# A change to a kernel

A Trainium2 kernel in raw Bass. Each change is traced through the code before it is run; then its result is given, and at the end why.

## The inputs

From the reference program:

~~~python
D_MODEL = 1024
BATCH = 1
SEQ = 512
DEPTH = 1
DSA_PATTERNS = ((128, 1), (512, 4), (2048, 16))
DSA_GROUPS = 3
DSA_HEADS = 8
DSA_HEAD_DIM = 64
DSA_WIDTH = DSA_HEADS * DSA_HEAD_DIM
DSA_BLOCK = 128
ROPE_THETA = 10000.0
GDN_HEADS = 8
GDN_KEY_DIM = 64
GDN_VAL_DIM = 64
GDN_K_WIDTH = GDN_HEADS * GDN_KEY_DIM
GDN_V_WIDTH = GDN_HEADS * GDN_VAL_DIM
GDN_CONV = 4
GDN_CHUNK = 64
NORM_EPS = 1e-6
IN_SIZES = (
    DSA_GROUPS * 3 * DSA_WIDTH,
    DSA_WIDTH,
    2 * GDN_K_WIDTH + GDN_V_WIDTH,
    GDN_V_WIDTH,
    GDN_HEADS,
    GDN_HEADS,
    D_MODEL,
    D_MODEL,
)
IN_WIDTH = sum(IN_SIZES)
GRID_W = 64
CTX_LEN = 256
HEAD_DIM = D_MODEL // 16
A_HEADS = 4
B_HEADS = 4
C_HEADS = 8
A_WIDTH = A_HEADS * HEAD_DIM
B_WIDTH = B_HEADS * HEAD_DIM
C_WIDTH = C_HEADS * HEAD_DIM
MIX_WIDTH = A_WIDTH + B_WIDTH + C_WIDTH
HGRN_CHUNK = 16
HGRN_F_FLOOR = 1e-20
RWKV_W_RANK = 64
RWKV_A_RANK = 64
RWKV_G_RANK = 128
RWKV_LN_EPS = 64e-5
NA_WIN_ROWS = 8
NA_WIN_COLS = 16
def setup_inputs(seed=0):
    out = dict(first_inputs(seed))
    for name, value in second_inputs(seed + 1).items():
        if name != "x":
            out[name + "_2"] = value
    return out
def setup_inputs(seed=0):
    import zlib
    import numpy as np
    out = dict(_drawn_inputs(seed))
    spreads = {}
    factors = {'gdn_norm_w': 3.034,
     'ctx_2': 13.748,
     'norm1_gain_2': 8.0,
     'norm2_gain_2': 37.808,
     'b_ada_2': 2.973,
     'hgrn_gn_gain_2': 64.0,
     'rwkv_w_up_2': 30.384,
     'rwkv_a0_2': 8.0,
     'rwkv_kk_scale_2': 200.0,
     'rwkv_k_a_2': 8.0,
     'rwkv_ln_gain_2': 200.0,
     'rwkv_ln_bias_2': 200.0,
     'na_q_gain_2': 64.0,
     'na_k_gain_2': 64.0,
     'na_rpb_2': 200.0,
     'b_router_group_2': 64.0,
     'b_router_expert_2': 64.0,
     'c_ctx_2': 6.438,
     'rwkv_w0_2': 8.0}
    for name, (base, spread) in spreads.items():
        noise = np.random.default_rng([zlib.crc32(name.encode()), seed]).standard_normal(out[name].shape)
        drawn = base * np.exp(spread * noise) if base else spread * noise
        out[name] = jnp.asarray(drawn.astype(out[name].dtype))
    for name, factor in factors.items():
        out[name] = (out[name] * factor).astype(out[name].dtype)
    return out
~~~

## The kernel

This version passes the check below. Parts that the changes do not touch are left out, as marked.

~~~python
import math
from contextlib import ExitStack
import numpy as np
import concourse.bass as bass
from concourse import mybir
F32 = mybir.dt.float32
ALU = mybir.AluOpType
ACT = mybir.ActivationFunctionType
AX = mybir.AxisListType
P = 128
S = 512
CTX = 256
T2 = CTX + S
D = 1024
KD = D // P
TT = S // P
TC = T2 // P
CT = CTX // P
HD = 64
N_EXP = 32
N_GRP = 4
EPG = N_EXP // N_GRP
D_EXP = 512
# ... lines 24 to 34 left out
        self.eng, self.sem, self.n = eng, sem, 0
# ... lines 36 to 54 left out
        s.sem = dict(zip(names, self.handles))
# ... lines 56 to 64 left out
class Program:
    def __init__(self, sems, **engines):
        self.sems, self.engines = list(sems), engines
def in_turn(*parts, over=None, start=0.0):
    total = over or start + sum(share for share, prog in parts)
    spans, at = [], start
# ... lines 71 to 92 left out
    spans, at = [], 0.0
# ... lines 94 to 108 left out
        self.ring, self.tiles, self.at, self.extra = ring, tiles, 0, None
        self.slot = [g % (self.N + 1) if g < wider else (g - wider) % self.N for g in range(len(tiles))]
        self.before = [max((b for b in range(g) if self.slot[b] == self.slot[g]), default=None) for g in range(len(tiles))]
# ... lines 112 to 137 left out
class Pairs:
    SEMS = ["halved", "folded", "prod", "copied", "added"]
    def __init__(self, nc, K, at, source, folds, banks, plain=0, ready=None):
        self.nc, self.K, self.at, self.source, self.folds, self.banks, self.plain, self.ready = nc, K, at, source, folds, banks, plain, ready
# ... lines 142 to 148 left out
    def halve(eng, ns, sem, x, y, done=0):
# ... lines 150 to 161 left out
    def fold(self, eng, ns, sem, q):
# ... lines 163 to 166 left out
        done, old, again = 4 * self.before(q), 5 * (self.before(q) - 1), q > self.plain
# ... lines 168 to 189 left out
    def multiply(self, eng, sem, q, halved=(0, 0, 0, 0)):
# ... lines 191 to 208 left out
        folded, prod, copied, added = 4 * self.before(q), 5 * self.before(q), self.copies(q), 3 * self.before(q)
# ... lines 210 to 214 left out
        sums = lambda i: lambda k: self.folds[:, i, k * P:(k + 1) * P]
# ... lines 216 to 228 left out
            eng.wait_ge(sem["added"], added)
# ... lines 230 to 247 left out
        eng.wait_ge(sem["added"], added + 2)
        product("X", own(1, 1), diffs(3), False).then_inc(used, 1)
    def part(self, eng, sem, q, i):
        at, prod = self.at(q), 5 * self.before(q)
# ... lines 252 to 254 left out
        at, prod, copied = self.at(q), 5 * self.before(q), self.copies(q)
# ... lines 256 to 258 left out
    def copy(self, eng, sem, q, i, raw, shape=None, unit=1):
# ... lines 260 to 267 left out
    def add(self, eng, sem, q, i, raw, shape=None, unit=1):
# ... lines 269 to 272 left out
        self.nc.vector.tensor_tensor(to, ps, to, ALU.add).then_inc(sem["added"], 1)
# ... lines 274 to 285 left out
            eng.wait_ge(sem["added"], 3 * self.before(q) + 3 - i)
# ... lines 287 to 291 left out
        at, i, g = min(waiting)
        waiting.remove((at, i, g))
        after = next(g, None)
# ... lines 295 to 322 left out
def projection(nc, K, h, tiles, banks, emptied=None, free=None, by_vector=False):
    n, first, ws = len(tiles), K.stream.take(len(tiles)), K.stream
    def place(t, out):
        bank, at, width = out[0], out[1], out[2]
# ... lines 327 to 388 left out
                sync.dma_start(to, of).then_inc(st.sem["loaded"], 16)
            sync.wait_ge(st.sem["loaded"], 16 * len(pairs))
def first_norm(nc, K, x, h, cos, sin, scratch, pieces, consts, late, sums):
    n = len(pieces)
    rate, acc, square = scratch[:, 0], scratch[:, 1], scratch[:, 2:4]
# ... lines 394 to 397 left out
        for i, (to, of) in enumerate(pieces):
# ... lines 399 to 402 left out
        for to, of in ((cos, consts["cos1"]), (sin, consts["sin1"])):
# ... lines 404 to 406 left out
        for to, of in late:
# ... lines 408 to 417 left out
                eng.wait_ge(sem["added"], k - 2)
            nc.scalar.activation(acc if k == 0 else square[:, k % 2], x[:, k], ACT.Square).then_inc(sem["squared"], 1)
        eng.wait_ge(sem["vecs"], 16)
        eng.wait_ge(sem["summed"], 1)
        nc.scalar.activation(rate, K.psum[:, sums], ACT.Ln, scale=1.0 / D, bias=K.eps).then_inc(sem["rooted"], 1)
        eng.wait_ge(sem["rooted"], 1)
        nc.scalar.activation(rate, rate, ACT.Exp, scale=-0.5).then_inc(sem["rooted"], 1)
# ... lines 425 to 427 left out
        eng.wait_ge(sem["added"], KD - 1)
# ... lines 429 to 433 left out
            eng.wait_ge(sem["squared"], k + 1)
# ... lines 435 to 437 left out
                    eng.wait_ge(sem["added"], k - 1)
                nc.vector.tensor_tensor(acc, acc, square[:, k % 2], ALU.add).then_inc(sem["added"], 1)
        eng.wait_ge(sem["tables"], 32)
        eng.wait_ge(sem["rooted"], 2)
# ... lines 442 to 449 left out
def roots(nc, eng, sem, K, bank, n_tok, slot, done):
    rstd = K.rstd[:, slot, :n_tok]
    nc.scalar.activation(rstd, K.psum[:, bank, :n_tok], ACT.Ln, scale=1.0 / D, bias=K.eps).then_inc(sem["rooted"], 1)
    eng.wait_ge(sem["rooted"], done + 1)
    nc.scalar.activation(rstd, rstd, ACT.Exp, scale=-0.5).then_inc(sem["rooted"], 1)
# ... lines 455 to 462 left out
                eng.wait_ge(sem["loaded"], 16)
            if k >= 2:
                eng.wait_ge(sem["used"], k - 1)
            nc.scalar.activation(square[:, k % 2], ctx[:, k], ACT.Square).then_inc(sem["squared"], 1)
# ... lines 467 to 472 left out
            eng.wait_ge(sem["squared"], k + 1)
# ... lines 474 to 479 left out
                eng.wait_ge(sem["loaded"], 16)
                eng.wait_ge(sem["rooted"], 2)
            link(nc.vector.scalar_tensor_tensor(out(k), ctx[:, k], gain[:, k:k + 1], K.rstd[:, 1, :CTX], ALU.mult, ALU.mult))
            nc.vector.tensor_scalar(out(k), out(k), shift[:, k:k + 1], None, ALU.add)
    return Program(["loaded", "squared", "used", "rooted", "v"], sync=sync, scalar=scalar, tensor=tensor, vector=vector)
# ... lines 485 to 488 left out
        nc.scalar.activation(r1, K.psum[:, sums[0]], ACT.Ln, scale=1.0 / D, bias=K.eps).then_inc(sem["rooted"], 1)
        eng.wait_ge(sem["rooted"], 1)
        nc.scalar.activation(r1, r1, ACT.Exp, scale=-0.5).then_inc(sem["rooted"], 1)
        eng.wait_ge(sem["scaled"], 1)
        nc.scalar.activation(r12, r12, ACT.Ln, scale=1.0 / D, bias=K.eps).then_inc(sem["rooted"], 1)
        eng.wait_ge(sem["rooted"], 3)
        nc.scalar.activation(r12, r12, ACT.Exp, scale=-0.5).then_inc(sem["rooted"], 1)
# ... lines 496 to 502 left out
        eng.wait_ge(sem["rooted"], 2)
        link(nc.vector.tensor_tensor(r12, r1, r1, ALU.mult))
        nc.vector.tensor_tensor(r12, r12, K.psum[:, sums[1]], ALU.mult).then_inc(sem["scaled"], 1)
        eng.wait_ge(sem["rooted"], 4)
# ... lines 507 to 516 left out
    bank = lambda g: (0, 2, 3, 5)[g % NB]
# ... lines 518 to 553 left out
def roped(nc, K, h, out, cos, sin, diffs, folds, raws, banks):
    n, quarter, ws = 12, HD // 2, K.stream
    first = ws.take(2 * n)
    two = Pairs(nc, K, lambda q: first + 2 * q, lambda q: (h, diffs), folds, banks, plain=1, ready=K.weighted)
    raw = lambda q: lambda i: raws[:, 2 * (q % 2) + i]
# ... lines 559 to 621 left out
def values(nc, K, h, v, z, banks, diffs, folds):
# ... lines 623 to 625 left out
    two = Pairs(nc, K, lambda q: first + n + 2 * q, lambda q: (h, diffs), folds, banks)
    raw = lambda q: lambda i: z[:, 2 * q + i]
# ... lines 628 to 680 left out
def rope(nc, K, tiles, n, cos, sin, banks, regrouped, loads):
    nb, nt = len(banks), len(tiles)
    same = lambda x: x
    grouped = lambda x: x.rearrange("p (c r n) -> p c r n", c=NA_BLOCKS, n=NA_COLS)
    def sync(eng, sem):
        yield 0.0
        for to, of in loads:
            eng.dma_start(to, of).then_inc(sem["loaded"], 16)
# ... lines 689 to 694 left out
    def vector(eng, sem):
        for t, x in enumerate(tiles):
            yield (t + 0.5) / nt
            if t == 0:
                eng.wait_ge(sem["loaded"], 16 * len(loads))
            eng.wait_ge(sem["rotated"], t + 1)
            own, of_tables = (grouped, by_column) if t < regrouped else (same, same)
            nc.vector.tensor_tensor(own(K.tmp[:, t % 2, :n]), own(K.psum[:, banks[t % nb], :n]), of_tables(sin), ALU.mult).then_inc(sem["read"], 1)
# ... lines 703 to 706 left out
    return Program(["loaded", "rotated", "read", "scaled"], sync=sync, tensor=tensor, vector=vector)
def attention(nc, K, items, ready, s_sb, pt_sb, stat, take, sbanks, tbanks, mbank):
    pairs = [(items[i], items[i + 1]) for i in range(0, len(items), 2)]
    n_pairs, nseg = len(pairs), len(items[0].segs)
    top = stat[:, 0:4 * nseg].rearrange("p (s h g) -> p s h g", s=2, h=2)
    at = 4 * nseg
# ... lines 713 to 722 left out
    def tensor(eng, sem):
# ... lines 724 to 743 left out
        def mix(p):
# ... lines 745 to 748 left out
            if p >= 1:
                eng.wait_ge(sem["taken"], p)
# ... lines 751 to 758 left out
            m.then_inc(sem["mixed"], 1)
# ... lines 760 to 775 left out
    def vector(eng, sem):
# ... lines 777 to 793 left out
        def invert(p):
            eng.wait_ge(sem["exped"], 2 * p + 2)
            if p >= 2:
                eng.wait_ge(sem["mixed"], p - 1)
            nc.vector.reciprocal(inv[:, p % 2], den[:, p % 2]).then_inc(sem["inverse"], 1)
        def take_pair(p):
            eng.wait_ge(sem["mixed"], p + 1)
            take(p, K.psum[:, mbank, :P], K.psum[:, mbank, P:2 * P], link).then_inc(sem["taken"], 1)
        def copy_side(p, side):
            for c, (par, j0, n, who) in enumerate(chunks_of[p], first[p]):
                if who == 1 and par == side:
                    eng.wait_ge(sem["turned"], c + 1)
                    if p >= 2:
                        eng.wait_ge(sem["mixed"], p - 1)
# ... lines 808 to 822 left out
    def scalar(eng, sem):
        for p in range(n_pairs + 1):
            yield (p + 0.7) / steps
            if p >= 1:
                for c, (par, j0, n, who) in enumerate(chunks_of[p - 1], first[p - 1]):
                    if who == 0:
                        eng.wait_ge(sem["turned"], c + 1)
                        if p >= 3:
                            eng.wait_ge(sem["mixed"], p - 2)
                        nc.scalar.activation(pt_sb[:, (p - 1) % 2, par, j0 * P:(j0 + n) * P], K.psum[:, tbanks[c % 2], :n * P], ACT.Copy).then_inc(sem["copied_act"], 1)
# ... lines 833 to 843 left out
def dilated_attention(nc, K, sb, qk, v, window, causal, far, stat, gated):
# ... lines 845 to 852 left out
    with Stage(nc, "dsa", "scored", "masked", "lowered", "exped", "turned", "copied_act", "copied_dve", "mixed", "taken") as st:
        sem = st.sem
# ... lines 855 to 857 left out
        def _(pe):
# ... lines 859 to 880 left out
            def mix(u):
                m, which, t = units[u]
                copied(pe, u)
                if u >= 2:
                    pe.wait_ge(sem["taken"], u - 1)
# ... lines 886 to 891 left out
                ins.then_inc(sem["mixed"], 1)
# ... lines 893 to 900 left out
        def _(dve):
# ... lines 902 to 916 left out
            for u in range(n_units + 3):
                if u < n_units:
                    mask(u)
                if 2 <= u < n_units + 2 and u % 2:
                    dve.wait_ge(sem["turned"], u - 1)
                    if u >= 4:
                        dve.wait_ge(sem["mixed"], u - 3)
                    nc.vector.tensor_copy(pt_sb[:, (u - 2) % 2].rearrange("p j n -> p (j n)"), K.psum[:, 4 + (u - 2) % 2]).then_inc(sem["copied_dve"], 1)
                if u >= 3:
                    m, which, t = units[u - 3]
                    dve.wait_ge(sem["mixed"], u - 2)
                    to = gated[:, m, t * P:(t + 1) * P] if which == 0 else far[:, m, t]
                    nc.vector.tensor_copy(to, K.psum[:, 6 + (u - 3) % 2, :P]).then_inc(sem["taken"], 1)
        @st.block.scalar
        def _(act):
            act.preload_act_table_set(LOG_EXP)
            for u in range(n_units + 2):
# ... lines 934 to 941 left out
                if u >= 2 and u % 2 == 0:
                    act.wait_ge(sem["turned"], u - 1)
                    if u >= 4:
                        act.wait_ge(sem["mixed"], u - 3)
                    w, last = u - 2, keys(u - 2) * P
# ... lines 947 to 950 left out
def dilated_join(nc, K, z, order, far, stat, far_stat, gated, banks):
    low, den = stat[:, 0], stat[:, 1]
    cols = lambda x: x.rearrange("p t h -> p (t h)")
    def tensor(eng, sem):
# ... lines 955 to 961 left out
        for m in range(4):
# ... lines 963 to 967 left out
            for which in range(2):
                for t in range(TT):
                    for par in range(2):
                        weight = stat[:, 0, which, t, 2 * m + par:2 * m + par + 1]
                        ins = nc.tensor.matmul(K.psum[par * HD:(par + 1) * HD, banks[2 * (m % 2) + which], t * P:(t + 1) * P],
                                               weight.broadcast_to([P, HD]), K.ident, start=True, stop=True)
# ... lines 974 to 980 left out
    def vector(eng, sem):
# ... lines 982 to 986 left out
        near, both = cols(low[:, 0]), cols(low[:, 1])
# ... lines 988 to 999 left out
        for m in range(4):
            yield 0.48 + 0.14 * m
            eng.wait_ge(sem["spread"], m + 1)
            tmp = K.tmp[:, m % 2]
            nc.vector.tensor_tensor(gated[:, m], gated[:, m], K.psum[:, banks[2 * (m % 2)]], ALU.mult)
            nc.vector.tensor_tensor(tmp.rearrange("p (i a) -> p i a", a=TT), natural(far[:, m]),
                                    K.psum[:, banks[2 * (m % 2) + 1]].rearrange("p (i a) -> p i a", a=TT), ALU.mult).then_inc(sem["joined"], 1)
            eng.wait_ge(sem["joined"], m + 1)
            link(nc.vector.tensor_tensor(gated[:, m], gated[:, m], tmp, ALU.add))
# ... lines 1009 to 1011 left out
def first_block(nc, K, a, x1):
    top = ExitStack()
    def sb(name, shape, stack=top):
        return stack.enter_context(nc.sbuf_tensor(name, shape, F32))
    h = sb("h1", [P, KD, S])
    K.stream.extra = sb("wring4", [P, KD * P])[:]
    K.gdn_gain = sb("gdn_gain", [P, S])
    held = ExitStack()
    def hold(name, shape):
        return held.enter_context(nc.sbuf_tensor(name, shape, F32, side="right"))
# ... lines 1022 to 1026 left out
    with ExitStack() as ph:
        qk, v = sb("qk", [P, 24, S], ph), sb("v", [P, 3, TT, S], ph)
        with ExitStack() as ph2:
            cos, sin = K.rstd[:, 0], K.rstd[:, 1]
# ... lines 1031 to 1047 left out
def second_buffers(nc, K):
    def sb(name, shape):
        return nc.alloc_sbuf_tensor(name, shape, F32, side="right")
    K.vecs2, K.rows2, K.reset = sb("vecs2", [P, N_VECS2]), sb("rows2", [P, 768]), sb("reset", [P, T2])
    at = 0
# ... lines 1053 to 1056 left out
    K.cond, K.b_ada, K.norm1, K.norm2 = take(16), take(48), take(8), take(8)
    K.hlb, K.mu, K.rw, K.na_gain, K.desc, K.eps_ln = take(8), take(9), take(18), take(2), take(8), take(1)
    K.count, K.one_row = take(SLOTS), take(N_EXP)
    K.mod, K.gains = sb("mod", [P, 48, 2]), sb("gains", [P, 3, KD])
def second_inputs(nc, K):
    K.far, K.inputs = ExitStack(), ExitStack()
    K.nqkv = [K.far.enter_context(nc.sbuf_tensor(n, shape, F32, side="right"))
              for n, shape in (("n_q", [P, 4, S]), ("n_k", [P, 4, T2]), ("n_v", [P, NCH, 512]))]
    K.h2 = K.inputs.enter_context(nc.sbuf_tensor("h2", [P, KD, T2], F32, side="right"))
# ... lines 1066 to 1070 left out
        at = 0.0
# ... lines 1072 to 1100 left out
def merge_stage(nc, K, a, h, x1, spare, gatedB, merged):
    ph = ExitStack()
    def sb(name, shape):
        return ph.enter_context(nc.sbuf_tensor(name, shape, F32))
# ... lines 1105 to 1107 left out
    after = {}
# ... lines 1109 to 1113 left out
    two = Pairs(nc, K, lambda q: first + 2 * q, lambda q: sources[q % 2], sb("m_folds", [P, 4, KD // 2 * P]), range(4), plain=1)
    raw = lambda q: lambda i: spare[:, 2 * (q % 2) + i]
    banks = 4
    with Stage(nc, "merge", "gated", "taken", "v", *two.SEMS, *[f"ada{j}" for j in range(ADA_SLOTS)],
               "vecs", "zero", "silud", "used", "adapted", "turned", "modded") as st:
        sem = st.sem
# ... lines 1120 to 1140 left out
        def _(pe):
# ... lines 1142 to 1154 left out
            def turn(g):
# ... lines 1156 to 1158 left out
                for q in range(4):
                    m = nc.tensor.transpose(K.psum[:, banks + 1, q * P:(q + 1) * P], out[:, g % 2, q * P:(q + 1) * P], K.ident[:])
# ... lines 1161 to 1170 left out
        def _(act):
# ... lines 1172 to 1174 left out
            def gate(q, i):
                two.whole(act, sem, q, i)
                nc.scalar.activation(raw(q)(i), raw(q)(i), ACT.Sigmoid).then_inc(sem["gated"], 1)
            for q in range(KD):
                for i in range(4):
                    if q >= 2 and (i < 2 or q < two.plain and i == 2):
                        act.wait_ge(sem["taken"], 2 * (q // 2 - 1) + i + 1)
# ... lines 1182 to 1184 left out
                    two.copy(act, sem, q, i, raw(q))
                for part in after.get(2 * q, []) + after.get(2 * q + 1, []):
                    if part % ADA_PARTS == ADA_PARTS - 1:
# ... lines 1188 to 1191 left out
                        nc.scalar.activation(out[:, g % 2], K.psum[:, banks], ACT.Copy).then_inc(sem["adapted"], 1)
# ... lines 1193 to 1199 left out
        def _(dve):
# ... lines 1201 to 1211 left out
            for q in range(KD):
                for i in range(3):
                    two.add(dve, sem, q, i, raw(q))
                if q % 2:
                    for i in range(2):
                        up, x = raw(q)(i), 2 * (q // 2) + i
                        two.whole(dve, sem, q, i)
                        dve.wait_ge(sem["gated"], x + 1)
                        link(nc.vector.tensor_tensor(up, up, raw(q - 1)(i), ALU.mult))
                        nc.vector.tensor_tensor(merged[:, x], merged[:, x], up, ALU.add).then_inc(sem["taken"], 1)
# ... lines 1222 to 1229 left out
def out_project(nc, K, src, x, gain, banks, sums, buffers, diffs, folds):
    n, ws = KD // 2, K.stream
    first, acc, square = ws.take(KD), buffers[:, 0:2], buffers[:, 2:4]
    two = Pairs(nc, K, lambda q: first + 2 * q, lambda q: (src, diffs), folds, banks, plain=1)
# ... lines 1234 to 1238 left out
    def tensor(eng, sem):
# ... lines 1240 to 1243 left out
        for i in range(2):
            nc.tensor.matmul(K.psum[:, sums[i]], K.ones, acc[:, i], start=True, stop=False)
        for i in range(2):
            eng.wait_ge(sem["squared"], 2 * (KD - 1) + i + 1)
            nc.tensor.matmul(K.psum[:, sums[i]], K.ones, square[:, i], start=False, stop=True)
    def vector(eng, sem):
        def total(t, which=(0, 1)):
            for i in which:
                eng.wait_ge(sem["squared"], 2 * t + i + 1)
                if t >= 2:
                    eng.wait_ge(sem["summed"], 2 * (t - 2) + i + 1)
                nc.vector.tensor_tensor(acc[:, i], acc[:, i], square[:, i], ALU.add).then_inc(sem["summed"], 1)
# ... lines 1256 to 1259 left out
        def more(q, i):
            ps, tile, cols = two.more(eng, sem, q, i)
            to = x[:, 2 * q + tile, cols]
            nc.vector.tensor_tensor(to, ps, to, ALU.add).then_inc(sem["added"], 1)
# ... lines 1264 to 1292 left out
    def scalar(eng, sem):
        for t in range(KD):
            yield (t // 2 + (0.65 + 0.5 * (t % 2) if t < 2 else 0.93 + 0.13 * (t % 2))) / n
            two.whole(eng, sem, t // 2, t % 2)
            for i in range(2):
                if t >= 2:
                    eng.wait_ge(sem["summed"], 2 * (t - 2) + i + 1)
                to = acc[:, i] if t == 0 else square[:, i]
                nc.scalar.activation(to, x[:, t], ACT.Square, scale=gain[:, t:t + 1] if i else 1.0).then_inc(sem["squared"], 1)
    return Program(["squared", "summed"] + two.SEMS, sync=ws.requests(first, KD), gpsimd=gpsimd, tensor=tensor, vector=vector, scalar=scalar)
def early_project(nc, K, a, ring, mix_h, mix_n, x, gain, tiles, banks):
    src = [mix_h[:, 0], mix_h[:, 1]] + [mix_n[:, k] for k in range(4)]
    n = len(tiles)
    def sync(eng, sem):
        for i, t in enumerate(tiles):
            yield i / n
            if i >= 2:
                eng.wait_ge(sem["done"], i - 1)
            eng.dma_start(ring[:, i % 2, 0:2], a["wo2"][t][:, 0:2]).then_inc(sem[f"w{i % 2}"], 16)
            eng.dma_start(ring[:, i % 2, 2:6], a["wo2"][t][:, 4:8]).then_inc(sem[f"w{i % 2}"], 16)
    def tensor(eng, sem):
        for i, t in enumerate(tiles):
            for k in range(6):
                if k % 2 == 0:
                    yield 0.1 + 0.88 * (i + k / 6) / n
                if k == 0:
                    eng.wait_ge(sem[f"w{i % 2}"], 32 * (i // 2 + 1))
                    if i >= 2:
                        eng.wait_ge(sem["taken"], i - 1)
                m = nc.tensor.matmul(K.psum[:, banks[i % 2]], ring[:, i % 2, k], src[k], start=(k == 0), stop=(k == 5))
            m.then_inc(sem["done"], 1)
    def vector(eng, sem):
        for i, t in enumerate(tiles):
            yield min(1.0, 0.1 + 0.88 * (i + 1.1) / n)
            eng.wait_ge(sem["done"], i + 1)
            nc.vector.scalar_tensor_tensor(x[:, t], K.psum[:, banks[i % 2]], gain[:, t:t + 1], x[:, t], ALU.mult, ALU.add).then_inc(sem["taken"], 1)
    return Program(["w0", "w1", "done", "taken"], sync=sync, tensor=tensor, vector=vector)
class Logits:
    def __init__(self, nc, stack, gain, shift):
        n = KD * (2 * N_LOGITS + 1)
        small = stack.enter_context(nc.sbuf_tensor("m_small", [P, n + 3 * N_LOGITS + 1 + 2 * TT], F32, side="right"))
        self.wr = small[:, 0:KD * N_LOGITS].rearrange("p (k n) -> p k n", k=KD)
        self.gained = small[:, KD * N_LOGITS:n].rearrange("p (k n) -> p k n", k=KD)
        self.base, self.br = small[:, n:n + N_LOGITS], small[:, n + N_LOGITS:n + 2 * N_LOGITS]
        n += 2 * N_LOGITS
        self.last = small[:, n:n + N_LOGITS + 1]
        n += N_LOGITS + 1
        self.rate, self.std = small[:, n:n + TT], small[:, n + TT:n + 2 * TT]
# ... lines 1341 to 1347 stand in the diff
        for to, of in loads:
            eng.dma_start(to, of).then_inc(sem["small"], 16)
        for t in range(KD):
            eng.dma_start(wide[:, t], a["wo2"][t][:, 2:4]).then_inc(sem["loaded"], 16)
        for c in range(weights.SOON):
            weights.request(eng, c)
    def tensor(eng, sem):
        yield 0.1
        eng.wait_ge(sem["small"], 16 * len(loads))
        for k in range(KD):
            m = nc.tensor.matmul(K.psum[:, 6, :N_LOGITS], pre.shift[:, k:k + 1].broadcast_to([P, P]), pre.wr[:, k], start=(k == 0), stop=(k == KD - 1))
        m.then_inc(sem["shifted"], 1)
        yield 1.0
        eng.wait_ge(mixed, 1)
        eng.wait_ge(sem["loaded"], 16 * KD)
        for t in range(KD):
            if t >= 5:
                eng.wait_ge(sem["taken"], t - 4)
            for k in range(2):
                if t == 0 and k == 1:
                    eng.wait_ge(mixed, 2)
                m = nc.tensor.matmul(K.psum[:, bank(t)], wide[:, t, k], mix_r[:, k], start=(k == 0), stop=(k == 1))
            m.then_inc(sem["done"], 1)
        eng.wait_ge(sem["gained"], 3)
# ... lines 1372 to 1385 stand in the diff
        nc.gpsimd.memset(pre.gained, 0.0).then_inc(sem["gained"], 1)
        nc.gpsimd.memset(pre.last, 0.0).then_inc(sem["zeroed"], 1)
        eng.wait_ge(sem["zeroed"], 1)
        nc.gpsimd.memset(pre.last[:, N_LOGITS:], 1.0).then_inc(sem["gained"], 1)
        eng.wait_ge(sem["small"], 16 * len(loads))
        eng.wait_ge(sem["gained"], 1)
        nc.gpsimd.tensor_tensor(pre.gained[:, :, :N_LOGITS], pre.wr, over_heads(pre.gain, N_LOGITS), ALU.mult).then_inc(sem["gained"], 1)
    def vector(eng, sem):
        def add(t):
            eng.wait_ge(sem["squared"], t + 1)
            if t >= 2:
                eng.wait_ge(sem["added"], t - 1)
            nc.vector.tensor_tensor(acc, acc, K.tmp[:, t % 2], ALU.add).then_inc(sem["added"], 1)
        yield 1.0
        for t in range(KD):
            eng.wait_ge(sem["done"], t + 1)
            nc.vector.scalar_tensor_tensor(x[:, t], K.psum[:, bank(t)], gain[:, t:t + 1], x[:, t], ALU.mult, ALU.add).then_inc(sem["taken"], 1)
            if t == 0:
                eng.wait_ge(sem["shifted"], 1)
# ... lines 1405 to 1410 stand in the diff
            eng.wait_ge(sem["taken"], t + 1)
            if t >= 3:
# ... lines 1413 to 1425 stand in the diff
    return ap.unsqueeze(len(ap.shape)).broadcast_to(shape)
def over_rows(ap, n):
    return ap.unsqueeze(1).broadcast_to([ap.shape[0], n] + list(ap.shape[1:]))
def beats(nc, K, bank, n):
    for i in range(n):
        nc.tensor.matmul(K.psum[:, bank, 0:P], K.ident, K.ones, start=True, stop=True)
class Seeds:
    def __init__(self, rep, own, x, t):
        self.rep, self.own, self.x, self.t = rep, own, x, t
SEED, FIRST_LEVEL, PRELUDE = 8, 3, 0.4
def invert(nc, K, at, xt, n_batch, early, work, lanes, banks, seeds, seed_banks, apart):
    btw, xw, yw = work
    late = HD - early
    eh, lh = slice(early, early + HD), slice(late, late + HD)
    halves = (slice(0, HD), slice(HD, P))
    upper = early > 0
    top = LEVELS - 1
    levels = range(FIRST_LEVEL, LEVELS)
    groups = n_batch // lanes
    steps = [(lanes * g + lane, lv, lane) for g in range(groups) for lv in levels for lane in range(lanes)]
    assert groups == 2
    lots = 2 if apart else 1
    n_it = 4 * n_batch // lots
    rows = range(SEED - 2, -1, -1) if upper else range(1, SEED)
    per_bank = S // (n_it * SEED)
    by_pool = lanes if apart else 2
    eye, own = K.levelc[:, 7, 0:SEED], K.levelc[:, 6]
    def masked(s):
        return sum(lv < top for b, lv, lane in steps[:s + 1])
    def row(g, i):
        bank = K.psum[:, seed_banks[2 * g + i // per_bank]]
        return bank[:, i % per_bank * n_it * SEED:(i % per_bank + 1) * n_it * SEED].rearrange("p (n c) -> p n c", c=SEED)
    def of_group(x, g):
        return x[:, g * n_it:(g + 1) * n_it]
    total, pre = len(steps), PRELUDE
    def when(x):
        return pre + (1 - pre) * min(1.0, x / total)
# ... lines 1463 to 1478 left out
    def tensor(eng, sem):
# ... lines 1480 to 1512 left out
        yield 0.2 * pre
# ... lines 1514 to 1539 left out
    def scalar(eng, sem):
        yield 0.0
        nc.scalar.activation(xt[lh, :, :, eh], own[lh].unsqueeze(1).unsqueeze(1).broadcast_to([HD, n_batch, 4, HD]), ACT.Copy, scale=0.0)
        for s, (b, lv, lane) in enumerate(steps):
# ... lines 1544 to 1549 left out
            h = lh if lv == top else slice(0, P)
            nc.scalar.activation(yw[h, lane], K.psum[h, banks[s % 2], :4 * HD].rearrange("p (i n) -> p i n", i=4), ACT.Copy).then_inc(sem["ycopied"], 1)
    def vector(eng, sem):
# ... lines 1553 to 1559 left out
        def solve(g, i):
# ... lines 1561 to 1563 left out
            cols = slice(r, SEED) if upper else slice(0, r + 1)
# ... lines 1565 to 1583 left out
        yield 0.1 * pre
        pack(0)
        eng.wait_ge(sem["eyed"], 1)
        for i in range(len(rows)):
            yield pre * (0.3 + 0.5 * i / len(rows))
# ... lines 1589 to 1591 left out
        for s in range(lanes):
            yield pre * 0.85
# ... lines 1594 to 1616 left out
def invert_stage(nc, K, name, at, xt, n_batch, early, work, seeds, lanes=4):
# ... lines 1618 to 1620 left out
def head_norm(nc, K, x, nt, nh, gain, square, stat, bias=None, eps=None, ready=None):
    def scalar(eng, sem):
        eng.preload_act_table_set(LOG_EXP)
        for t in range(nt):
            yield 0.1 * t
            nc.scalar.activation(square[:, t], x[:, t], ACT.Square).then_inc(sem["squared"], 1)
        yield 0.5
        eng.wait_ge(sem["summed"], 1)
        nc.scalar.activation(stat, stat, ACT.Ln, scale=1.0 / HD, bias=K.eps if eps is None else eps).then_inc(sem["rooted"], 1)
        eng.wait_ge(sem["rooted"], 1)
        nc.scalar.activation(stat, stat, ACT.Exp, scale=-0.5).then_inc(sem["rooted"], 1)
    def vector(eng, sem):
        link = Chain(eng, sem["v"])
        yield 0.4
        eng.wait_ge(sem["squared"], nt)
# ... lines 1636 to 1647 left out
    return Program(["squared", "summed", "rooted", "v"], scalar=scalar, vector=vector)
def head_norm_stage(nc, K, name, x, nt, nh, gain, square, stat, bias=None, eps=None):
    weave(nc, name, head_norm(nc, K, x, nt, nh, gain, square, stat, bias, eps))
def rms(nc, K, tiles, n, gains, mean, banks, after=2.5, early=1.0):
# ... lines 1652 to 1654 left out
    def scalar(eng, sem):
        for group in groups:
            for t in group:
# ... lines 1658 to 1660 left out
                nc.scalar.activation(K.tmp[:, t % 2, :n(t)], tiles[t], ACT.Square).then_inc(sem["squared"], 1)
# ... lines 1662 to 1668 left out
    def tensor(eng, sem):
        for t in range(nt):
            yield (t + 0.5) / nt
            eng.wait_ge(sem["squared"], t + 1)
            if t >= nb:
                eng.wait_ge(sem["scaled"], t - nb + 1)
            nc.tensor.matmul(root(t), K.head_ones, K.tmp[:, t % 2, :n(t)], start=True, stop=True).then_inc(sem["summed"], 1)
# ... lines 1676 to 1680 left out
    return Program(["squared", "summed", "logged", "rooted", "scaled"], scalar=scalar, tensor=tensor, vector=vector)
def l2(nc, K, tiles, n, gains, floor, banks):
    nb, nt = len(banks), len(tiles)
    def scalar(eng, sem):
        for t, x in enumerate(tiles):
            r = K.rstd[:, t % 2, :n(t)]
# ... lines 1687 to 1689 left out
            nc.scalar.activation(K.tmp[:, t % 2, :n(t)], x, ACT.Square).then_inc(sem["squared"], 1)
# ... lines 1691 to 1695 left out
    def tensor(eng, sem):
        for t, x in enumerate(tiles):
            yield (t + 0.15) / nt
            eng.wait_ge(sem["squared"], t + 1)
            if t >= nb:
                eng.wait_ge(sem["floored"], t - nb + 1)
            nc.tensor.matmul(K.psum[:, banks[t % nb], :n(t)], K.head_ones, K.tmp[:, t % 2, :n(t)], start=True, stop=True).then_inc(sem["summed"], 1)
    def vector(eng, sem):
        for t, x in enumerate(tiles):
            r = K.rstd[:, t % 2, :n(t)]
# ... lines 1706 to 1713 left out
    return Program(["squared", "summed", "floored", "rooted", "scaled"], scalar=scalar, tensor=tensor, vector=vector)
# ... lines 1715 to 1744 left out
def gdn_rows(nc, K, g, beta, g_scr, Gt, wide, qkv, q_e, kb_e, row_e, banks):
# ... lines 1746 to 1750 left out
    def tensor(eng, sem):
# ... lines 1752 to 1756 left out
        for i in range(8):
# ... lines 1758 to 1761 left out
            for c in range(TT):
                at = 8 * c + 2 * m
                ins = nc.tensor.matmul(K.psum[:, bank_of(i), c * P:(c + 1) * P], wide[:, which, at:at + 2].rearrange("p a b -> p (a b)"),
                                       (K.upto, K.ident)[which], start=True, stop=True)
# ... lines 1766 to 1853 left out
def gdn_scan(nc, K, xt, attn, q_e, kb_e, row_e, k_decay, v_beta, state, zz, vn, upd, o, banks):
# ... lines 1855 to 1899 left out
    def scalar(eng, sem):
        for c in range(TT):
# ... lines 1902 to 1905 left out
            nc.scalar.activation(vn[:], K.psum[:, banks[1]], ACT.Copy).then_inc(sem["vcopied"], 1)
            yield (c + 0.9) / TT
            eng.wait_ge(sem["out"], c + 1)
            nc.scalar.activation(o[:, c], K.psum[:, banks[2]], ACT.Copy).then_inc(sem["ocopied"], 1)
    return Program(["ks", "z", "vn", "vcopied", "kv", "out", "state", "v", "ocopied"], tensor=tensor, vector=vector, scalar=scalar)
def gated_delta(nc, K, a, h, diffs, x1, join, held, gatedA, gatedB, merged):
    ph = ExitStack()
    def sb(name, shape, stack=ph):
        return stack.enter_context(nc.sbuf_tensor(name, shape, F32))
# ... lines 1915 to 1925 left out
    small = pool[:, 8192:8192 + 3 * 32 * SEED].rearrange("p (x n c) -> p x n c", x=3, c=SEED)
# ... lines 1927 to 1958 left out
def conv(nc, K, h, diffs, folds, x_c, qkv, banks, w_ba, ba, loads):
# ... lines 1960 to 1962 left out
    raw = lambda q: lambda i: x_c[:, 2 * (q % 2) + i, 3:]
# ... lines 1964 to 1968 left out
    def tensor(eng, sem):
# ... lines 1970 to 1972 left out
        eng.wait_ge(sem["loaded"], 16 * len(loads))
# ... lines 1974 to 1978 left out
    def scalar(eng, sem):
# ... lines 1980 to 1982 left out
        for q in range(n):
            for i in range(4):
# ... lines 1985 to 1987 left out
                two.copy(eng, sem, q, i, raw(q))
# ... lines 1989 to 1994 left out
    def vector(eng, sem):
# ... lines 1996 to 1998 left out
        for q in range(n):
            for i in range(3):
                yield (q + (0.65, 0.8, 0.92)[i]) / n
                two.add(eng, sem, q, i, raw(q))
# ... lines 2003 to 2012 left out
    def sync(eng, sem):
        yield 0.0
        for to, of in loads:
            eng.dma_start(to, of).then_inc(sem["loaded"], 16)
# ... lines 2017 to 2019 left out
NCH = TC
ORDER = (list(range(NCH)), list(range(CT))[::-1] + list(range(CT, NCH))[::-1])
# ... lines 2022 to 2026 left out
class Projected:
    def __init__(self):
        self.contexts = (0, 1, 5, 6)
    def ready(self, eng, q):
        eng.wait_ge(self.sem["copied"], self.two.copies(q + 1))
        if self.two.before(q + 1):
            eng.wait_ge(self.sem["added"], 3 * self.two.before(q + 1))
        eng.wait_ge(self.sem["emptied"], 2 * sum(c <= q for c in self.contexts))
    def done(self, eng):
        self.ready(eng, 6)
def hgrn_projections(nc, K, h2, f, q_, nq, nk, diffs, folds, banks):
# ... lines 2038 to 2049 left out
    def raw(q):
# ... lines 2051 to 2378 left out
def hgrn(nc, K, h2, mix, others, x1):
    ph = ExitStack()
    def sb(name, shape, stack=ph):
        return stack.enter_context(nc.sbuf_tensor(name, shape, F32))
    q, f, k, c, e = sb("h_q", [P, 2, T2]), sb("h_f", [P, 4, T2]), sb("h_k", [P, 4, T2]), sb("h_c", [P, 4, T2]), sb("h_e", [P, 4, T2])
    ig, acc = sb("h_ig", [P, NCH, 512]), sb("h_acc", [P, 2, 2, TT, P])
# ... lines 2385 to 2458 left out
def rwkv_projections(nc, K, h2, p_mix, px, diffs, folds, banks):
    n, ws = 4, K.stream
    first = ws.take(2 * n + 1)
    last = first + 2 * n
# ... lines 2463 to 2466 left out
    raw = lambda i: px[:, i, CTX + 2:CTX + 2 + S]
# ... lines 2468 to 2600 left out
def rwkv(nc, K, ph, p_mix, kk, v_T, g_T, up_w, mix, filler, rep):
    def sb(name, shape, stack=ph):
        return stack.enter_context(nc.sbuf_tensor(name, shape, F32))
# ... lines 2604 to 2610 left out
def rwkv_end(nc, K, y, mean, sq, extra, g, mix, banks):
    stat = mean[:, 16:32]
    heads = lambda x: x.rearrange("p t (h d) -> p (t h) d", d=HD)
    side = lambda x, m: x[:, :, m * P:(m + 1) * P]
# ... lines 2615 to 2664 left out
def rwkv_direction(nc, K, d, up_w, r_, k_, p_mix, kk, v_T, bonus, y, filler, rep, end):
    ph = ExitStack()
    def sb(name, shape, stack=ph):
        return stack.enter_context(nc.sbuf_tensor(f"r{d}_{name}", shape, F32))
# ... lines 2669 to 2804 left out
def rwkv_products(nc, K, d, kke, koT, bt, cd, xt, v_T, re, e_tot, y, kz, wu, moves, end):
    first, last = ORDER[d][0], ORDER[d][-1]
# ... lines 2807 to 2986 left out
def rwkv_scores(nc, K, d, r_, kk, kd, ak, both, bias, at, bt, cd, spare, small, banks):
# ... lines 2988 to 3005 left out
    def pairs(x):
# ... lines 3007 to 3174 left out
SLOTS = 64
N_EXTRA = 2 * S // SLOTS
STORED = N_EXP - 2
def place(nc, K, link, ready, bank, scr, pos, weights, kept, share, lots, lots_i, n_lots, pscr):
# ... lines 3179 to 3184 left out
    last = S // SLOTS - 1
# ... lines 3186 to 3226 left out
def experts(nc, K, a, x1, mod, gains, out, result, expert_w, pre):
# ... lines 3228 to 3230 left out
    def sb(name, shape, stack=ph, dt=F32):
        return stack.enter_context(nc.sbuf_tensor(name, shape, dt))
# ... lines 3233 to 3252 left out
class ExpertWeights:
    N, EARLY, SOON = 9, 4, 6
# ... lines 3255 to 3271 left out
    def rest(self, nc, stack):
        assert nc.sbuf_base <= self.room
        stack.enter_context(nc.sbuf_tensor("m_room", [P, (self.room - nc.sbuf_base) // 4 + self.EARLY * KD * D_EXP], F32))
# ... lines 3275 to 3332 left out
def experts_stage(nc, K, a, h_tok, rank, result, W, weights, slots, place_rest, pos, kept, share, lots, lots_i, n_lots, gain_row, out, pre):
    pairs, last = N_EXP // 2, N_EXP // 2 - 1
# ... lines 3335 to 3568 left out
def second_block(nc, K, a, x1, out):
    ph = ExitStack()
    def sb(name, shape, stack=ph):
        return stack.enter_context(nc.sbuf_tensor(name, shape, F32))
    mod, gains = K.mod, K.gains
    with ExitStack() as p1:
# ... lines 3575 to 3610 left out
        expert_w, pre = ExpertWeights(nc, K, a, ph, x1, room), Logits(nc, ph, gains[:, 2], mod[:, 24:32, 0])
# ... lines 3612 to 3618 left out
def build(nc, a, out):
# ... lines 3620 to 3622 left out
    def sb(name, shape):
        return top.enter_context(nc.sbuf_tensor(name, shape, F32))
# ... lines 3625 to 3764 left out
~~~

## The check

Each version is built for the chip and then run in the instruction-level simulator with its race detector on. The run must end, and the outputs must be finite and agree with the reference within bounds. A version can fail by a data race, a semaphore race, a deadlock, NaN or inf, wrong values, a read of memory that it has not written, or a refusal by the build. The simulator fills memory that was never written with NaN and refuses most reads of bytes that still belong to an earlier tile.

## Change 1, to the kernel above

~~~diff
--- before.py
+++ after.py
@@ -1341,7 +1341,8 @@
         self.gain, self.shift = gain, shift
 N_LOGITS, LOGITS, BACK = 36, 3, 4
 def last_project(nc, K, a, wide, mix_r, x, gain, mixed, weights, pre, loads):
-    acc, raw, n_lg = K.rstd[:, 1], K.tmp[:N_LOGITS + 1, 0], N_LOGITS + 1
+    acc, n_lg = K.rstd[:, 1], N_LOGITS + 1
+    side = lambda x: slice(x * HD, x * HD + n_lg)
     bank = lambda t: t if t < 5 else t - 5
     def sync(eng, sem):
         yield 0.0
@@ -1372,14 +1373,17 @@
         eng.wait_ge(sem["taken"], LOGITS + 1)
         for k in range(KD):
             eng.wait_ge(sem["taken"], k + 1)
-            nc.tensor.matmul(K.psum[:n_lg, LOGITS], pre.gained[:, k], x[:, k], start=(k == 0), stop=False)
+            nc.tensor.matmul(K.psum[side(k % 2), LOGITS], pre.gained[:, k], x[:, k], start=(k < 2), stop=False)
         eng.wait_ge(sem["added"], KD - 2)
-        nc.tensor.matmul(K.psum[:n_lg, LOGITS], pre.last, acc, start=False, stop=False)
+        nc.tensor.matmul(K.psum[side(0), LOGITS], pre.last, acc, start=False, stop=True)
         eng.wait_ge(sem["squared"], KD)
-        nc.tensor.matmul(K.psum[:n_lg, LOGITS], pre.last, K.tmp[:, (KD - 1) % 2], start=False, stop=True).then_inc(sem["logits"], 1)
+        nc.tensor.matmul(K.psum[side(1), LOGITS], pre.last, K.tmp[:, (KD - 1) % 2], start=False, stop=True).then_inc(sem["logits"], 1)
         eng.wait_ge(sem["lifted"], 1)
+        eng.wait_ge(sem["lifted_too"], 1)
         for t in range(TT):
-            m = nc.tensor.transpose(K.psum[:, BACK, t * n_lg:(t + 1) * n_lg], raw[:, t * P:(t + 1) * P], K.ident[:n_lg, :n_lg])
+            for i in range(2):
+                m = nc.tensor.matmul(K.psum[:, BACK, t * n_lg:(t + 1) * n_lg], K.tmp[side(i), 0, t * P:(t + 1) * P], K.ident[side(i), side(i)],
+                                     start=(i == 0), stop=(i == 1))
         m.then_inc(sem["back"], 1)
     def gpsimd(eng, sem):
         yield 0.0
@@ -1405,6 +1409,8 @@
                 nc.vector.tensor_tensor(pre.base, K.psum[:, 6, :N_LOGITS], pre.br, ALU.add)
             if t >= 2:
                 add(t - 1)
+        eng.wait_ge(sem["logits"], 1)
+        nc.vector.tensor_copy(K.tmp[side(1), 0], K.psum[side(1), LOGITS]).then_inc(sem["lifted_too"], 1)
     def scalar(eng, sem):
         yield 1.0
         for t in range(KD):
@@ -1413,13 +1419,13 @@
                 eng.wait_ge(sem["added"], t - 2)
             nc.scalar.activation(acc if t == 0 else K.tmp[:, t % 2], x[:, t], ACT.Square).then_inc(sem["squared"], 1)
         eng.wait_ge(sem["logits"], 1)
-        nc.scalar.activation(raw, K.psum[:n_lg, LOGITS], ACT.Copy).then_inc(sem["lifted"], 1)
+        nc.scalar.activation(K.tmp[side(0), 0], K.psum[side(0), LOGITS], ACT.Copy).then_inc(sem["lifted"], 1)
         eng.wait_ge(sem["back"], 1)
         nc.scalar.activation(pre.rate, K.psum[:, BACK, 0:TT * n_lg].rearrange("p (t n) -> p t n", n=n_lg)[:, :, N_LOGITS], ACT.Ln,
                              scale=1.0 / D, bias=K.eps).then_inc(sem["rooted"], 1)
         eng.wait_ge(sem["rooted"], 1)
         nc.scalar.activation(pre.rate, pre.rate, ACT.Exp, scale=-0.5)
-    return Program(["loaded", "small", "zeroed", "gained", "shifted", "done", "taken", "squared", "added", "logits", "lifted", "back", "rooted"],
+    return Program(["loaded", "small", "zeroed", "gained", "shifted", "done", "taken", "squared", "added", "logits", "lifted", "lifted_too", "back", "rooted"],
                    sync=sync, gpsimd=gpsimd, tensor=tensor, vector=vector, scalar=scalar)
 def over_heads(ap, n=HD):
     shape = list(ap.shape) + [n]
~~~

### Trace

1. The diff, hunk by hunk.
 - Hunk 1 drops `raw` and adds `side(x)`. With HD = 64 and n_lg = 37, side(0) = 0:37 and side(1) = 64:101.
 - Hunk 2 (tensor): logits matmuls alternate between `K.psum[0:37, 3]` and `K.psum[64:101, 3]`. The `acc` matmul goes to side 0 and the last square to side 1. A wait on `lifted_too` is added, and four transposes become eight accumulating matmuls into bank BACK = 4.
 - Hunk 3 (vector): waits for `logits`, copies bank 3 side 1 to `K.tmp[64:101, 0]`, and increments `lifted_too`.
 - Hunk 4 (scalar): copies side 0 only. The semaphore list gains `lifted_too`.

2. Names. Is `raw` still read anywhere in `last_project`? The printed lines together with the hunks cover the whole function. The old uses were the transpose and the activation, and both are rewritten. `lifted_too` is declared, incremented once by vector and waited once by tensor at 1, so it has a single source.

3. Logits accumulation. k=0 writes side 0 with start=True and k=1 writes side 1 with start=True; k=2 to 7 use start=False. Does k=1's start wipe side 0? The Trainium skill's PSUM page says that `first_mm` clears the bank over the quadrants written. Side 0 writes partitions 0-36, quadrants 0 and 1. Side 1 writes 64-100, quadrants 2 and 3. The clears are disjoint, so the two groups stay independent although both lie in bank 3.

4. Operands there. `pre.gained[:, k]` is [128, 37] and `x[:, k]` is [128, 512], so the output is 37 x 512 fp32, exactly one 2 KiB bank. Contraction is over all 128 rows, so both sides span the same row groups and differ only in column tile, starting at 0 or 64. Different column tiles may share a bank on disjoint partitions.

5. Sums. Even k plus `acc` go to side 0; odd k plus the square of t=7 (`K.tmp[:, 1]`) go to side 1. `pre.last` is zero except column 36, which is 1. Column 36 of `gained` is zero. `acc` starts as square 0 and vector runs add(1) to add(6), which is `added` = 6 = KD - 2, the value waited. Adding both sides later gives all eight tiles and all eight squares, so the arithmetic is complete.

6. Completion of logits. Only the final side 1 matmul increments `logits`. Could side 0's last matmul still be running? The skill's TensorE page states that matmuls complete in program order, including packed tiles. The single increment therefore covers side 0.

7. Reuse of `K.tmp[:, 0]`. Its last square is t=6. The reader is add(6), issued at t=7 in the vector loop and completing as `added` = 6. Tensor waits for `added` 6 before the matmuls that give `logits`. Both copies wait for `logits`, so neither overwrites an unread square. Scalar writes partitions 0-36 and vector 64-100, which are disjoint bytes. The gap 37-63 is never read by the new matmuls.

8. The two copies read bank 3 at once, one on ScalarE and one on VectorE. Is that a bank conflict? ScalarE touches quadrants 0 and 1, VectorE quadrants 2 and 3. The PSUM rule is by bank and quadrant, and different quadrants measured clean. A start at 64 with 37 partitions stays in 64-127.

9. Deadlock. Vector now waits for `logits` after its loop. `logits` needs `taken` 8, `added` 6 and `squared` 8. Vector has already issued all of `taken` and add(6), while scalar's squares need only `taken` and `added` up to 5. Tensor then waits for `lifted` and `lifted_too`, and neither depends on `back`. No cycle appears.

10. The return matmuls. For t=0, i=0: stationary `K.tmp[0:37, 0, 0:128]`, moving `K.ident[0:37, 0:37]`, output `K.psum[:, 4, 0:37]`, start=True. i=1: stationary `K.tmp[64:101, 0, 0:128]`, moving `K.ident[64:101, 64:101]`, same output, stop=True. Start partitions match, and the identity blocks are true 37 x 37 identities. For t=1 the start clears bank bits, but t=0's pair is already finished in issue order. The last pair, t=3, writes columns 111:148. Values and shapes are right.

11. Which array tiles are these? K = 37 from partition 0 lies in rows 0-63, and K = 37 from partition 64 lies in rows 64-127. They are different row tiles. Each has 128 stationary columns, so each writes all four quadrants of bank 4, and the same 37 columns. Step 4's exemption covers column tiles with disjoint partitions and does not apply here.

12. Does a line order i=0 before i=1? The loop body holds only `nc.tensor.matmul(...)`; the only increment is `back` after the last one. The waits on `lifted` and `lifted_too` stand before the loop. The skill's PSUM page says that different row tiles cannot access one bank at the same time, that software must synchronise them, and that two such writes into one bank and quadrant raise a collision at four or more columns. Here there are 37 columns. Completion in program order does not help, since matmuls in distinct row groups run concurrently, a few nanoseconds apart. Each i=1 to next i=0 boundary has the same exposure: seven neighbouring pairs in all.

13. The old code had one transpose per t, all from rows 0-36, hence a single row tile. The hazard is new with this diff.

14. Bank 4's earlier user is t=4. `taken` 8 is waited before the logits finish, so that reuse is closed. Scalar reads BACK only after `back`.

15. Weighing: sums, copies, semaphores and column tiling all close. What remains is the unordered pair of row tiles writing the same elements of bank 4, a PSUM bank conflict within TensorE. It is met at the first t, before any wrong value would be read. The doubt is whether queue order on one engine is accepted by the detector as sufficient; if so, the version would pass. The forecast is a race over PSUM.

Verdict before the run: it fails with a data race (chance of passing: 42 in 100).

### Result

The version failed with a data race.

~~~text
PsumBankConflict: PSUM bank conflict (core 0): PE WRITE(psum) and the earlier PE WRITE(psum) both use PSUM bank 4, partitions 0-31, and nothing orders them: the earlier instruction is PE instruction #5530 and engine PE is only synchronized with PE instructions through #5529. PSUM collision: two Tensor Engine matmuls from different row tiles (stationary operands at SBUF partitions 0 and 64, tiling mode 64x128) write the same PSUM bank quadrant (partitions 0-127 and 0-127) without ordering. The PE array runs different row tiles of one tiling mode concurrently; on trn2 this is NRT error 1004 (PSUM_COLLISION) at 4 or more fp32 columns per matmul and silently wrong sums at 1-2 columns.
Prior Instruction I-13960 :  PE Matmult wait:S[po2_0_lifted_too]>=1 out=[dt.float32@psum_set+2048:[[4096, 128], [1, 37]]] in=[dt.float32@const_set:[[1024, 37], [1, 37]], dt.float32@tmp_set:[[1024, 37], [1, 128]]] start_tensor_calc=True stop_tensor_calc=False tile_size=(64, 128) tile_position=(0, 0) 
Current Instruction I-13961 :  PE Matmult out=[dt.float32@psum_set+2048:[[4096, 128], [1, 37]]] in=[dt.float32@const_set+65600:[[1024, 37], [1, 37]], dt.float32@tmp_set+65536:[[1024, 37], [1, 128]]] start_tensor_calc=False stop_tensor_calc=True tile_size=(64, 128) tile_position=(64, 0) 
~~~

## Trying a fix

Steps 11 and 12 already found this fault. The message's stationary operands at partitions 0 and 64, mode 64x128, are `K.tmp[side(0)]` and `K.tmp[side(1)]`; #5530 is the i=0 matmul into PSUM bank 4, and nothing orders the i=1 matmul behind it.

~~~diff
--- before.py
+++ after.py
@@ -1383,5 +1383,5 @@
         for t in range(TT):
             for i in range(2):
-                m = nc.tensor.matmul(K.psum[:, BACK, t * n_lg:(t + 1) * n_lg], K.tmp[side(i), 0, t * P:(t + 1) * P], K.ident[side(i), side(i)],
+                m = nc.tensor.matmul(K.psum[:, BACK, t * n_lg:(t + 1) * n_lg], K.tmp[:, 0, t * P:(t + 1) * P], K.ident[:, side(i)],
                                      start=(i == 0), stop=(i == 1))
         m.then_inc(sem["back"], 1)
~~~

All eight matmuls now contract 128 rows from partition 0, so they share one row tile and queue order suffices. `K.ident[:, side(i)]` selects rows 0-36 or 64-100 and multiplies the others by zero. Those others hold finite squares of tile 6 or the other side's finite sums, and the standing waits cover them. Counts and space stay unchanged. The remaining risk is a second fault later on, or routing that shifts with the rounding of the split sums. Chance of passing: 84 in 100.

The patched version passed the check.

The run bears out the cause and the forecast: with one row tile for all eight matmuls, queue order satisfies the detector, and the stale but finite rows of `K.tmp[:, 0]` do no harm to the values. The patched version was not run on a chip. It cures the fault without a new wait and keeps the split sums and both copies.

## Why change 1 failed

The Trainium skill's PSUM page gives the rule that decides the case: different row tiles must not access one bank at the same time, and software must order them. Before the change, every transpose took its operands from one row tile, so queue order was enough. A chip would be harmed: the page measured error 1004 at four or more fp32 columns per matmul, and here there are 37.

The trace in hindsight. Steps 11 and 12 decided it, and they hold: the operand partitions give two row tiles, the output is one bank, and no semaphore stands between them. Step 10 has the operands and the output right, but its remark that t=0's pair is already finished when t=1's start clears the bits does not hold: the i=1 matmul of t=0 and the i=0 matmul of t=1 lie in different row tiles and may run at the same time, as step 12 says of that boundary. Step 12 also rightly set aside program-order completion.

The doubt in step 15, whether queue order satisfies the detector, is settled: it does not for different row tiles of one tiling mode that write one PSUM bank and quadrant, and the patched version shows that it does within one row tile. Step 8's two copies in different quadrants were not reported in either run.

To carry over. When two TensorE instructions of one tiling mode take their operands from different row tiles and write into one PSUM bank and quadrant, whether or not they accumulate into the same elements, check that a semaphore wait or an explicit drain orders them; TensorE queue order does not separate different row tiles of one tiling mode. Keeping both in one row tile, or giving each row tile its own bank, removes the need for that wait.
